# A change to a kernel

A Trainium2 kernel in raw Bass. Each change is traced through the code before it is run; then its result is given, and at the end why.

## The inputs

From the reference program:

~~~python
D_MODEL = 2048
BATCH = 1
SEQ = 256
DEPTH = 2
DEC_BATCH = 8
DEC_SEQ = 1
PAST_LEN = 2048
PAGE_SIZE = 128
N_EVEN = (DEPTH + 1) // 2
N_ODD = DEPTH // 2
HEAD_DIM = 128
H_A = D_MODEL // (2 * HEAD_DIM)
DK_A = HEAD_DIM
DV_A = HEAD_DIM
H_B = D_MODEL // (2 * HEAD_DIM)
DH_B = HEAD_DIM
MOBA_BLOCK = 256
MOBA_TOPK = 3
MOBA_QCHUNK = 16
ROT_DIM = DH_B // 4
ROPE_THETA = 500000.0
H_C = 8
DK_C = D_MODEL // H_C
DV_C = D_MODEL // H_C
RET_THETA = 10000.0
SCAN_CHUNK = 64
D_FF = 256 * ((8 * D_MODEL // 3 + 255) // 256)
CONV_W = 3
EPS = 1e-6
A_W = H_A * DK_A
B_W = H_B * DH_B
EVEN_IN = 4 * A_W + 3 * B_W
ODD_IN = 2 * H_C * DK_C + 2 * H_C * DV_C
PAGES_PER_BLOCK = MOBA_BLOCK // PAGE_SIZE
kernel_name = 'hgrn2_moba_retention_convffn_step'
_drawn_inputs = setup_inputs
def setup_inputs(seed: int = 0) -> dict:
    key = jax.random.key(seed)
    ks = jax.random.split(key, 24)
    f32 = jnp.float32
    n_pages = PAST_LEN // PAGE_SIZE
    used = DEC_BATCH * n_pages
    n_pool = used + max(1, used // 4)
    def nrm(k, shape, s):
        return jax.random.normal(k, shape, f32) * s
    perm = jax.random.permutation(ks[0], n_pool)
    page_table = perm[:used].reshape(DEC_BATCH, n_pages).astype(jnp.int32)
    return {
        'x_prompt': nrm(ks[1], (BATCH, SEQ, D_MODEL), 1.0),
        'x_sample': nrm(ks[2], (DEC_BATCH, DEC_SEQ, D_MODEL), 1.0),
        'cache_k': nrm(ks[3], (N_EVEN, n_pool, PAGE_SIZE, H_B, DH_B), 1.0),
        'cache_v': nrm(ks[4], (N_EVEN, n_pool, PAGE_SIZE, H_B, DH_B), 1.0),
        'page_table': page_table,
        'state_hgrn': nrm(ks[5], (N_EVEN, DEC_BATCH, H_A, DK_A, DV_A), 0.5),
        'state_ret': nrm(ks[6], (N_ODD, DEC_BATCH, H_C, DK_C, DV_C), 1.0),
        'state_conv': nrm(ks[7], (DEPTH, DEC_BATCH, CONV_W - 1, D_FF), 1.0),
        'norm_mix': 1.0 + nrm(ks[8], (DEPTH, D_MODEL), 0.05),
        'norm_ffn': 1.0 + nrm(ks[9], (DEPTH, D_MODEL), 0.05),
        'norm_final': 1.0 + nrm(ks[10], (D_MODEL,), 0.05),
        'w_in_even': nrm(ks[11], (N_EVEN, D_MODEL, EVEN_IN), D_MODEL ** -0.5),
        'w_out_even': nrm(ks[12], (N_EVEN, A_W + B_W, D_MODEL), (A_W + B_W) ** -0.5),
        'gn_hgrn': 1.0 + nrm(ks[13], (N_EVEN, A_W), 0.05),
        'lb_hgrn': nrm(ks[14], (N_EVEN, A_W), 0.5),
        'w_in_odd': nrm(ks[15], (N_ODD, D_MODEL, ODD_IN), D_MODEL ** -0.5),
        'w_out_odd': nrm(ks[16], (N_ODD, H_C * DV_C, D_MODEL), (H_C * DV_C) ** -0.5),
        'gn_ret': 1.0 + nrm(ks[17], (N_ODD, H_C * DV_C), 0.05),
        'w_ffn_in': nrm(ks[18], (DEPTH, D_MODEL, 2 * D_FF), D_MODEL ** -0.5),
        'conv_w': nrm(ks[19], (DEPTH, CONV_W, D_FF), CONV_W ** -0.5),
        'conv_b': nrm(ks[20], (DEPTH, D_FF), 0.01),
        'w_ffn_out': nrm(ks[21], (DEPTH, D_FF, D_MODEL), D_FF ** -0.5),
    }
def setup_inputs(seed=0):
    import zlib
    import numpy as np
    out = dict(_drawn_inputs(seed))
    spreads = {}
    factors = {'conv_b': 7.269}
    for name, (base, spread) in spreads.items():
        noise = np.random.default_rng([zlib.crc32(name.encode()), seed]).standard_normal(out[name].shape)
        drawn = base * np.exp(spread * noise) if base else spread * noise
        out[name] = jnp.asarray(drawn.astype(out[name].dtype))
    for name, factor in factors.items():
        out[name] = (out[name] * factor).astype(out[name].dtype)
    return out
~~~

## The kernel

This version passes the check below. Parts that the changes do not touch are left out, as marked.

~~~python
from contextlib import ExitStack
import numpy as np
import concourse.bass as bass
from concourse import mybir
F32 = mybir.dt.float32
F32R = mybir.dt.float32r
I32 = mybir.dt.int32
ALU = mybir.AluOpType
ACT = mybir.ActivationFunctionType
AX_X = mybir.AxisListType.X
P = 128
SEQ, DEC = 256, 8
TOK = SEQ + DEC
D_MODEL, D_FF = 2048, 5632
MT = D_MODEL // P
FT = D_FF // P
HEADS = 8
# ... lines 18 to 21 left out
CHUNK = 64
NCH = SEQ // CHUNK
LEVELS = 6
EPS = 1e-6
RK = 256
SLOTS = 8
UNIT = 4 * P
# ... lines 29 to 34 left out
V_GNH = 5 * MT
V_GNR = V_GNH + HEADS
# ... lines 37 to 39 left out
ZE = 7 * HEADS
Z_Q, Z_K, Z_V, Z_G = (2 * HEADS * n for n in range(4))
ZO = 8 * HEADS
class Steps:
    def __init__(self, sem, names):
        self.sem, self.names, self.K = sem, list(names), len(names)
        self.index = {n: k + 1 for k, n in enumerate(self.names)}
        assert len(self.index) == self.K
        self.next = 0
    def one(self, name):
        assert self.names[self.next % self.K] == name, (self.names[self.next % self.K], name)
        self.next += 1
        return 1
    def at(self, name, turn=0):
        return turn * self.K + self.index[name]
    def before(self, turn):
        return turn * self.K
class Phase:
    def __init__(self, kind, weights, first, tiles, ktu, src, t0):
        self.kind, self.w, self.first, self.n, self.ktu, self.src, self.t0 = kind, weights, first, tiles, ktu, src, t0
        self.u0 = 4 * t0
    def end(self):
        return self.t0 + self.n
def hybrid_step(nc, x_in, vecs, conv_state, w_even_in, w_even_out, w_odd_in, w_odd_out, w_f0_in, w_f0_o0, w_f0_o1,
# ... lines 64 to 67 left out
    with ctx:
        def sb(name, shape, dt=F32, stack=ctx):
            return stack.enter_context(nc.sbuf_tensor(name, shape, dt))
        def sem(name):
            return ctx.enter_context(nc.semaphore(name))
        raw = sb("raw", [P, SLOTS, UNIT])
        whi = sb("whi", [P, SLOTS, UNIT], F32R)
        wlo = sb("wlo", [P, SLOTS, UNIT], F32R)
        x = sb("x", [P, MT, TOK])
        hA = (sb("hA_hi", [P, MT, TOK], F32R), sb("hA_lo", [P, MT, TOK], F32R))
        vec = sb("vec", [P, V_ALL])
        rstd = sb("rstd", [P, TOK])
# ... lines 80 to 86 stand in the diff
            def se(name, shape, dt=F32):
                return sb(name, shape, dt, part)
            ze = se("ze", [P, ZE, TOK])
# ... lines 90 to 106 left out
            vs = se("vs", [P, HEADS, DEC])
# ... lines 108 to 124 left out
            with ExitStack() as sub:
# ... lines 126 to 129 left out
                t1 = sh("t1", [P, TOK])
                t2 = sh("t2", [P, TOK])
                lsg = sh("lsg", [P, TOK])
                ka = sh("ka", [P, TOK])
# ... lines 134 to 142 left out
                kv8 = sh("kv8", [8, 2 * P])
                qm = sh("qm", [P, 8, 8])
                so8 = sh("so8", [8, P])
# ... lines 146 to 152 left out
        with ExitStack() as part:
# ... lines 154 to 159 left out
            Sst = sq_("Sst", [P, NCH, P])
            S0 = sq_("S0", [P, DEC, P])
            vm8 = sq_("vm8", [8, 8, P])
            oT = sq_("oT", [P, TOK])
        with ExitStack() as part:
# ... lines 165 to 168 left out
            dmat = so("dmat", [P, 384])
# ... lines 170 to 173 left out
            r1 = so("r1", [P, TOK])
            r2 = so("r2", [P, TOK])
            qr = so("qr", [P, 2, TOK])
            kr = so("kr", [P, 2, TOK])
            vw = so("vw", [P, 2, TOK])
# ... lines 179 to 181 left out
            Sf = so("Sf", [P, 2, RK])
            R0 = so("R0", [P, 2, 2, 2, RK])
# ... lines 184 to 186 left out
            ro8 = so("ro8", [8, RK])
            roT = so("roT", [P, 2, TOK])
# ... lines 189 to 203 left out
        phases = []
# ... lines 205 to 207 left out
        E_IN = add("z_even", w_even_in, 0, ZE, 4, hA)
        E_OUT = add("out_norm_hB", w_even_out, 0, MT, 4, hA)
# ... lines 210 to 224 left out
        O_OUT = add("out_norm_hB", w_odd_out, 0, MT, 4, hA)
        F1 = ffn(w_f1_in, (w_f1_o0, w_f1_o1, w_f1_o2), "out_final")
        E_OUT.norm, F0[-1].norm, O_OUT.norm, F1[-1].norm = (1, V_FFN0), (2, V_MIX1), (3, V_FFN1), (4, V_FINAL)
        x_landed = sem("x_landed")
        const_landed = sem("const_landed")
# ... lines 230 to 238 stand in the diff
        ab_cleared = sem("ab_cleared")
        cst_landed, cout_stored = sem("cst_landed"), sem("cout_stored")
        RP = sem("rope_swapped")
        RV = Steps(sem("rope_vector"), ["cos", "sin", "add"])
# ... lines 243 to 246 left out
        kv_stored = sem("kv_stored")
        BV = Steps(sem("attn_vector"), ["masked", "max0", "max1", "negmax", "recip", "p0", "p1", "o_lo"])
        BA = Steps(sem("attn_scalar"), ["q", "v", "v_rows", "exp0", "exp1", "pT", "o_hi"])
        BP = Steps(sem("attn_tensor"), ["scores", "v_turned", "p_turned", "o"])
# ... lines 251 to 263 stand in the diff
        SV = Steps(sem("sel_vector"), SVn)
        SA = Steps(sem("sel_scalar"), ["own", "G", "exp", "oexp"])
        SP_ = Steps(sem("sel_tensor"), ["own", "gates", "mxT", "mxb", "den"])
        v_landed = [sem(f"v_landed{n}") for n in range(4)]
        v_used, v_saved = sem("v_used"), sem("v_saved")
        pb_ready, om_ready, o8_ready = sem("pb_ready"), sem("om_ready"), sem("o8_ready")
        TV = Steps(sem("tail_vector"), ["pv", "sum", "lo"])
        TA = Steps(sem("tail_scalar"), ["hi"])
# ... lines 272 to 282 stand in the diff
        consts = [(ident[:, :], c_ident), (eye8[:, :], c_eye8), (eye[:, :, :], c_eye), (cau[:, :], c_causal),
                  (ropeb[:, :, :], c_rope_b), (perm[:, :], c_perm)]
# ... lines 285 to 288 left out
        def tile(buf, t, a=0, b=TOK):
            return buf[:, bass.ds(t, 1), a:b].rearrange("p o n -> p (o n)")
        def col(t):
            return vec[:, bass.ds(t, 1)]
        ab_s = ab[:, PAD + SEQ:CONV_COLS].rearrange("p (b c) -> p b c", c=3)
        block = ctx.enter_context(nc.Block())
        @block.sync
# ... lines 296 to 318 stand in the diff
        @block.tensor
        def _(pe):
            mm, tr = nc.tensor.matmul, nc.tensor.transpose
            def stream_tile(p, i, j):
# ... lines 323 to 325 left out
                for k in range(4):
                    pe.wait_ge(lo_done, 8 * i + (p.u0 + 4 * j + k + 1))
                    for q in range(p.ktu):
                        kt, c = k * p.ktu + q, slice(q * P, (q + 1) * P)
                        hi, lo = whi[:, 4 * j + k, c], wlo[:, 4 * j + k, c]
                        first, last = kt == 0, kt == 4 * p.ktu - 1
# ... lines 332 to 353 left out
            def attention_head(h):
# ... lines 355 to 357 left out
                mm(m[0][:, P:384], qh[:, P:SEQ], tile(ze, h + Z_KB, 0, SEQ), start=False, stop=True,
                   skip_group_check=True).then_inc(BP.sem, BP.one("scores"))
# ... lines 360 to 367 left out
                mm(m[3][:, P:SEQ], vtok[:, 1, :], pT[:, SEQ:384], start=False, stop=True,
                   skip_group_check=True).then_inc(BP.sem, BP.one("o"))
            def hgrn_head(h):
# ... lines 371 to 394 left out
                pe.wait_ge(HV.sem, HV.at("s4", h))
# ... lines 396 to 403 left out
                pe.wait_ge(HV.sem, HV.at("qm", h))
                for k, w in enumerate("ab"):
                    mm(m[1 + k][:, :], kv8[:, 0:P], vm8[:, 4 * k:4 * k + 4, :], start=True, stop=True)\
                        .then_inc(HP.sem, HP.one(f"kv_{w}"))
                pe.wait_ge(HV.sem, HV.at(f"sn{DEC - 1}", h))
                for b in range(DEC):
# ... lines 410 to 416 stand in the diff
                pe.wait_ge(QV.sem, QV.before(h))
                pe.wait_ge(QV.sem, QV.at("kx2", h))
                for d in range(2):
                    mm(m[0][:, 0:SEQ], kr[:, d, 0:P], qr[:, d, 0:SEQ], start=(d == 0), stop=False, skip_group_check=True)
# ... lines 421 to 423 left out
                pe.wait_ge(QA.sem, QA.at("vw", h))
# ... lines 425 to 433 left out
                pe.wait_ge(QA.sem, QA.at("v_rows", h))
# ... lines 435 to 445 left out
                ins.then_inc(QP.sem, QP.one("sfin"))
# ... lines 447 to 451 left out
                for q in range(4):
                    pe.wait_ge(QV.sem, QV.at(f"vm{q}", h))
                    for d in range(2):
                        if q >= 1:
                            pe.wait_ge(QV.sem, QV.at(f"s{d}_{q - 1}", h))
                        mm(m[1 + d][:, :], rkv8[:, d * P:(d + 1) * P], rvm[:, :, :], start=True, stop=True)\
                            .then_inc(QP.sem, QP.one(f"kv{q}{d}"))
                    if q >= 1:
                        sample_out(q - 1)
                pe.wait_ge(QV.sem, QV.at("s1_3", h))
# ... lines 462 to 468 stand in the diff
                    ins = mm(m[2][:, 0:TOK], ones[:, :], roT[:, e, :], start=(e == 0), stop=(e == 1))
                ins.then_inc(QP.sem, QP.one("ssum"))
                pe.wait_ge(QA.sem, QA.at("square", h))
                for e in range(2):
                    ins = mm(m[3][:, 0:TOK], ones[:, :], kr[:, e, :], start=(e == 0), stop=(e == 1))
                ins.then_inc(QP.sem, QP.one("vsum"))
            def sample_out(q):
                for b in range(2):
                    for d in range(2):
                        ins = mm(m[0][0:8, 0:RK], rqm[:, d, 2 * q + b, :], R0[:, q % 2, b, d, :],
                                 start=(q == 0 and b == 0 and d == 0), stop=(q == 3 and b == 1 and d == 1))
# ... lines 480 to 486 stand in the diff
                stream_tile(E_IN, 0, j)
            stream(E_IN, 1, 4)
# ... lines 489 to 537 left out
            with pe.Fori(0, DEC) as b:
# ... lines 539 to 548 left out
                for h in range(HEADS):
                    ins = mm(m[2][:, h:h + 1], om[:, h * P:(h + 1) * P], ones[0:8, 0:1], start=(h == 0), stop=(h == HEADS - 1),
                             skip_group_check=True)
# ... lines 552 to 575 left out
        def _(act):
# ... lines 577 to 579 left out
            def hi_tile(p, i, j):
                for k in range(4):
                    if k % 2 == 0:
                        act.wait_ge(raw_landed[2 * j + k // 2], 16 * i + 16 * (p.u0 // 8 + 1))
                    if not (isinstance(i, int) and p.u0 + 8 * i == 0):
                        act.wait_ge(unit_used, 8 * i + (p.u0 + 4 * j + k + 1 - SLOTS))
# ... lines 586 to 594 stand in the diff
                    n, g = p.norm
                    act.wait_ge(tile_free, t + (p.t0 + 1))
                    if p.kind == "out_final":
                        act.wait_ge(NFV, t)
                        A(sq[:, :], tile(x, t), ACT.Square).then_inc(NFA, 1)
# ... lines 600 to 606 left out
                elif p.kind.startswith("ffn"):
                    pair = i + p.pair0
                    turn = pair + FT * p.layer
# ... lines 610 to 615 left out
                    A(sil[:, :], cv1[:, :], ACT.Silu).then_inc(FA.sem, FA.one("silu"))
# ... lines 617 to 633 left out
                A(vtok[:, :, :], m[1][:, 0:SEQ].rearrange("p (s e) -> p s e", s=2), ACT.Copy).then_inc(BA.sem, BA.one("v_rows"))
# ... lines 635 to 641 left out
                A(tile(hA[0], h + HEADS, 0, SEQ), m[3][:, 0:SEQ], ACT.Copy).then_inc(BA.sem, BA.one("o_hi"))
            def hgrn_head(h):
# ... lines 644 to 650 left out
                A(t1[:, :], t2[:, :], ACT.Ln, bias=1.0).then_inc(HA.sem, HA.one("ln"))
                act.wait_ge(HV.sem, HV.at("mxf", h))
                A(ka[:, :], t2[:, :], ACT.Exp, scale=-1.0).then_inc(HA.sem, HA.one("ka"))
# ... lines 654 to 659 left out
                A(hv[:, :, :], m[2][:, 0:SEQ].rearrange("p (s e) -> p s e", s=2), ACT.Copy).then_inc(HA.sem, HA.one("v_rows"))
# ... lines 661 to 668 left out
                A(kv8[:, :], m[0][0:8, 0:2 * P], ACT.Copy).then_inc(HA.sem, HA.one("kv8"))
                act.wait_ge(HP.sem, HP.at("so", h))
                A(so8[:, :], m[3][0:8, 0:P], ACT.Copy).then_inc(HA.sem, HA.one("so8"))
                A(oT[:, 0:SEQ], m[5][:, 0:SEQ], ACT.Copy).then_inc(HA.sem, HA.one("o_p"))
                act.wait_ge(HP.sem, HP.at("so_turned", h))
# ... lines 674 to 679 stand in the diff
                act.wait_ge(QV.sem, QV.before(h))
                act.wait_ge(QP.sem, QP.before(h))
                A(vw[:, :, :], zo[:, bass.ds(h * 2 + Z_V, 2), :], ACT.Copy).then_inc(QA.sem, QA.one("vw"))
                act.wait_ge(QP.sem, QP.at("v_turned", h))
                A(rv[:, :, :], m[1][:, :].rearrange("p (s e) -> p s e", s=2), ACT.Copy).then_inc(QA.sem, QA.one("v_rows"))
                act.wait_ge(QP.sem, QP.at("sfin", h))
                act.wait_ge(r_sf_stored, 16 * h)
                A(Sf[:, :, :], m[4][:, :].rearrange("p (d e) -> p d e", d=2), ACT.Copy).then_inc(QA.sem, QA.one("sfin"))
                act.wait_ge(QP.sem, QP.at("t8", h))
                A(rkv8[:, :], m[5][0:8, :], ACT.Copy).then_inc(QA.sem, QA.one("kv8"))
                act.wait_ge(QP.sem, QP.at("so", h))
                A(ro8[:, :], m[0][0:8, 0:RK], ACT.Copy).then_inc(QA.sem, QA.one("ro8"))
                A(roT[:, :, 0:SEQ], m[3][:, :].rearrange("p (e t) -> p e t", e=2), ACT.Copy).then_inc(QA.sem, QA.one("o_p"))
                act.wait_ge(QP.sem, QP.at("so_turned", h))
# ... lines 694 to 699 stand in the diff
            act.wait_ge(x_landed, 32)
            with act.Fori(0, MT) as t:
# ... lines 702 to 707 stand in the diff
                A(qm8[:, :], qt8[:, :], ACT.Copy, scale=eye8[:, bass.ds(b, 1)]).then_inc(q_picked, 1)
            def copy_query(b):
# ... lines 710 to 739 left out
            act.wait_ge(SV.sem, SV.at("vs"))
# ... lines 741 to 752 left out
            with act.Fori(0, DEC) as b:
                act.wait_ge(v_used, PAGES * b)
                A(Pb[:, :], S[:, bass.ds(b, 1), :, :].rearrange("p o g h -> p (o g h)"), ACT.Copy).then_inc(pb_ready, 1)
                act.wait_ge(o8_ready, b + 1)
                A(oS[:, :, bass.ds(b, 1)].rearrange("p h o -> p (h o)"), m[2][:, 0:HEADS], ACT.Copy).then_inc(v_saved, 1)
            act.wait_ge(TV.sem, TV.at("sum"))
            A(hA[0][:, HEADS:MT, SEQ:TOK], oS2[:, :, :], ACT.Copy).then_inc(TA.sem, TA.one("hi"))
# ... lines 760 to 770 stand in the diff
            act.wait_ge(tile_free, O_IN.end())
            with act.Fori(0, HEADS) as h:
                retention_head(h)
            act.wait_ge(QV.sem, QV.before(HEADS))
            act.wait_ge(r_s0_stored, 128 * HEADS)
# ... lines 776 to 787 stand in the diff
            def lo_tile(p, i, j):
                for k in range(4):
                    dve.wait_ge(hi_done, 8 * i + (p.u0 + 4 * j + k + 1))
                    n = p.ktu * P
                    v.tensor_tensor(wlo[:, 4 * j + k, 0:n], raw[:, 4 * j + k, 0:n], whi[:, 4 * j + k, 0:n].bitcast(F32),
# ... lines 793 to 797 left out
            def norm_tile(n, t, g, dst):
                dve.wait_ge(NA.sem, t * 2 + NA.at("hi", MT * n))
                v.scalar_tensor_tensor(out=tile(dst[1], t), in0=tile(x, t), scalar=col(t + g),
                                       in1=tile(dst[0], t).bitcast(F32), op0=ALU.mult, op1=ALU.subtract)\
                    .then_inc(NV.sem, NV.one("lo"))
                dve.wait_ge(NA.sem, t * 2 + NA.at("square", MT * n))
                dve.wait_ge(NV.sem, t * 2 + NV.at("lo", MT * n))
# ... lines 805 to 811 stand in the diff
                    dve.wait_ge(unit_used, 4 * t + (p.u0 + 4))
                bank = st[j]
                if p.kind.startswith("z_"):
                    v.tensor_tensor(tile(ze if p.kind == "z_even" else zo, t), bank[:, 0:TOK], rstd[:, :], ALU.mult)\
# ... lines 816 to 826 left out
                elif j == 0:
                    pair = i + p.pair0
                    turn = pair + FT * p.layer
# ... lines 830 to 844 left out
                else:
                    pair = i + p.pair0
                    turn = pair + FT * p.layer
                    dve.wait_ge(unit_used, 4 * t + (p.u0 + 4))
                    v.tensor_tensor(bt[:, :], bank[:, 0:TOK], rstd[:, :], ALU.mult).then_inc(tile_free, 1)
                    dve.wait_ge(FA.sem, FA.at("silu", turn))
# ... lines 851 to 854 left out
                    dst = hid1 if p.kind == "ffn_hid1" else hA
# ... lines 856 to 884 left out
                        v.tensor_tensor(z_, rt[:, 0, :], rt[:, 1, :], ALU.add).then_inc(RV.sem, RV.one("add"))
# ... lines 886 to 909 left out
                dve.wait_ge(BA.sem, BA.at("o_hi", h))
                v.tensor_tensor(tile(hA[1], h + HEADS, 0, SEQ), m[3][:, 0:SEQ], tile(hA[0], h + HEADS, 0, SEQ).bitcast(F32),
                                ALU.subtract).then_inc(BV.sem, BV.one("o_lo"))
            def hgrn_head(h):
                f = tile(ze, h + Z_FA)
                dve.wait_ge(HA.sem, HA.at("ln", h))
# ... lines 916 to 963 left out
                v.tensor_copy(Sst[:, 0, :], m[4][:, 0:P]).then_inc(HV.sem, HV.one("s1"))
# ... lines 965 to 969 left out
                dve.wait_ge(HA.sem, HA.at("kv8", h))
                v.tensor_tensor(vm8[:, :, :], kv8[:, None, P:2 * P].to_broadcast([8, 8, P]), eye8[:, :, None].to_broadcast([8, 8, P]),
                                ALU.mult).then_inc(HV.sem, HV.one("vm"))
                v.tensor_tensor(qm[:, :, :], ze[:, bass.ds(h + Z_QA, 1), SEQ:TOK].to_broadcast([P, 8, 8]), eye[:, :, :], ALU.mult)\
                    .then_inc(HV.sem, HV.one("qm"))
                dve.wait_ge(h_s0_landed, 16 * h + 16)
                for b in range(DEC):
                    if b % 4 == 0:
                        dve.wait_ge(HP.sem, HP.at("kv_a" if b == 0 else "kv_b", h))
                    v.scalar_tensor_tensor(out=S0[:, b, :], in0=S0[:, b, :], scalar=fg[:, b:b + 1],
                                           in1=m[1 + b // 4][:, (b % 4) * P:(b % 4 + 1) * P], op0=ALU.mult, op1=ALU.add)\
# ... lines 981 to 988 stand in the diff
                dve.wait_ge(HA.sem, HA.at("o_hi", h))
                v.tensor_tensor(tile(hA[1], h), t2[:, :], tile(hA[0], h).bitcast(F32), ALU.subtract).then_inc(HV.sem, HV.one("o_lo"))
# ... lines 991 to 1046 left out
            def retention_head(h):
# ... lines 1048 to 1074 left out
                ins.then_inc(QV.sem, QV.one("qm"))
                dve.wait_ge(QA.sem, QA.at("kv8", h))
                for q in range(4):
# ... lines 1078 to 1083 left out
                    for d in range(2):
                        dve.wait_ge(QP.sem, QP.at(f"kv{q}{d}", h))
                        v.scalar_tensor_tensor(out=R0[:, q % 2, :, d, :], in0=R0[:, q % 2, :, d, :], scalar=gam[:, bass.ds(h, 1)],
                                               in1=m[1 + d][:, :].rearrange("p (b e) -> p b e", b=2), op0=ALU.mult, op1=ALU.add)\
                            .then_inc(QV.sem, QV.one(f"s{d}_{q}"))
                dve.wait_ge(QP.sem, QP.at("ssum", h))
                v.tensor_scalar(r1[:, :], m[2][:, 0:TOK], 1.0 / RK, None, ALU.mult).then_inc(QV.sem, QV.one("mean"))
                dve.wait_ge(QV.sem, QV.at("mean", h))
                v.tensor_tensor(roT[:, :, :], roT[:, :, :], r1[:, None, :].to_broadcast([P, 2, TOK]), ALU.subtract)\
# ... lines 1093 to 1101 stand in the diff
                dve.wait_ge(QA.sem, QA.at("silu", h))
                v.tensor_tensor(qr[:, :, :], roT[:, :, :], vw[:, :, :], ALU.mult).then_inc(QV.sem, QV.one("gated"))
                dve.wait_ge(QA.sem, QA.at("o_hi", h))
# ... lines 1105 to 1111 stand in the diff
            with dve.Fori(0, MT) as t:
                norm_tile(0, t, V_MIX0, hA)
# ... lines 1114 to 1120 stand in the diff
                    evac(E_IN, i, j)
            dve.wait_ge(const_landed, 16 * N_CONST)
            dve.wait_ge(tile_free, HEADS)
# ... lines 1124 to 1155 left out
            v.tensor_copy(vs[:, :, :], ze[:, Z_VB:Z_VB + HEADS, SEQ:TOK]).then_inc(SV.sem, SV.one("vs"))
            dve.wait_ge(SV.sem, SV.at("vs"))
# ... lines 1158 to 1177 left out
            dve.wait_ge(TA.sem, TA.at("hi"))
            v.tensor_tensor(hA[1][:, HEADS:MT, SEQ:TOK], oS2[:, :, :], hA[0][:, HEADS:MT, SEQ:TOK].bitcast(F32), ALU.subtract)\
                .then_inc(TV.sem, TV.one("lo"))
            dve.wait_ge(kv_stored, 32)
            start_phase(E_OUT)
            body(E_OUT)
            turn_over(E_OUT, F0[0])
            def clear_pad(n):
# ... lines 1186 to 1199 stand in the diff
            dve.wait_ge(tile_free, O_IN.end())
            dve.wait_ge(oc_landed, 16 * 5)
            with dve.Fori(0, HEADS) as h:
                retention_head(h)
            dve.wait_ge(QV.sem, QV.before(HEADS))
            dve.wait_ge(QP.sem, QP.before(HEADS))
            dve.wait_ge(r_s0_stored, 128 * HEADS)
            dve.wait_ge(r_sf_stored, 16 * HEADS)
            start_phase(O_OUT)
# ... lines 1209 to 1233 stand in the diff
                if not first:
                    pool.wait_ge(used, b * PAGES + (g - 3))
                pool.dma_start(ring[:, g % 4, :], cache[bass.ds(page, 1), :, :].rearrange("o t n -> t (o n)"))\
# ... lines 1237 to 1245 left out
            pool.dma_start(vT_out, ze[:, Z_VB:Z_VB + HEADS, :]).then_inc(kv_stored, 16)
            pool.wait_ge(BV.sem, BV.before(HEADS))
            pool.wait_ge(BP.sem, BP.before(HEADS))
            pool.wait_ge(BA.sem, BA.before(HEADS))
            pool.wait_ge(SV.sem, SV.at("vs"))
# ... lines 1251 to 1266 stand in the diff
            pool.wait_ge(h_stored, 32 * HEADS)
            pool.dma_start(blk[:, :], c_blk).then_inc(sel_landed, 16)
            for g in range(PAGES):
                load_page(cache_v, vring, 0, g, v_landed, v_used, g < 4)
            with pool.Fori(1, DEC) as b:
                for g in range(PAGES):
                    load_page(cache_v, vring, b, g, v_landed, v_used, False)
# ... lines 1274 to 1327 stand in the diff
    return np.ascontiguousarray(w.reshape(2, k // 256, P, n // P, P).transpose(3, 0, 2, 1, 4)).reshape(n // P, 2, P, 2 * ktu * P)
def _columns(a):
# ... lines 1330 to 1375 left out
    A, B = 4 * HEADS * P, HEADS * P
# ... lines 1377 to 1414 left out
~~~

## The check

Each version is built for the chip and then run in the instruction-level simulator with its race detector on. The run must end, and the outputs must be finite and agree with the reference within bounds. A version can fail by a data race, a semaphore race, a deadlock, NaN or inf, wrong values, a read of memory that it has not written, or a refusal by the build. The simulator fills memory that was never written with NaN and refuses most reads of bytes that still belong to an earlier tile. The race detector takes semaphore waits and drains, with what follows from them, as order. Queue order serves between TensorE's matmuls and transposes, except in the row-tile case below; on another engine it does not order a compute instruction's write after an earlier compute instruction's read, whatever the distance. It also counts as data races, when nothing orders them, two engines on one PSUM bank and 32-partition quadrant, reads included; two matmuls from different row tiles of one tiling mode into one bank and quadrant; and two Pool instructions in which different Q7 cores both read or both write the same 16 partitions, the cores being counted from each operand's start partition. A wait on an engine's compute instruction covers its earlier compute instructions. Most reads of SBUF or PSUM bytes last written under another tensor's name are refused, padding included.

## Change 1, to the kernel above

~~~diff
--- before.py
+++ after.py
@@ -80,7 +80,7 @@
         acc = sb("acc", [P, TOK])
         sq = sb("sq", [P, TOK])
         var = sb("var", [P, TOK])
-        minus_half = sb("minus_half", [P, TOK])
+        root_tmp = sb("root_tmp", [P, TOK])
         ones = sb("ones", [P, P])
         ident = sb("ident", [P, P])
         with ExitStack() as part:
@@ -230,9 +230,11 @@
         raw_landed = [sem(f"raw_landed{n}") for n in range(SLOTS // 2)]
         hi_done, lo_done, unit_used, tile_free = sem("hi_done"), sem("lo_done"), sem("unit_used"), sem("tile_free")
         consts_set = sem("consts_set")
-        acc_cleared, norm_summed, var_ready, rstd_ready = sem("acc_cleared"), sem("norm_summed"), sem("var_ready"), sem("rstd_ready")
+        acc_cleared, norm_summed = sem("acc_cleared"), sem("norm_summed")
         NV = Steps(sem("norm_vector"), ["lo", "sum"])
-        NA = Steps(sem("norm_scalar"), ["hi", "square"])
+        NA = Steps(sem("norm_scalar"), ["square", "hi"])
+        IV = Steps(sem("root_vector"), ["var", "n1", "n2", "rstd"])
+        IA = Steps(sem("root_scalar"), ["ln", "rough"])
         FV = Steps(sem("ffn_vector"), ["a_prompt", "c1", "c2", "c3", "u_prompt", "u_sample", "hid_lo"])
         FA = Steps(sem("ffn_scalar"), ["history", "new_p", "new_s", "silu", "hid_hi"])
         y_ready, y_stored = sem("y_ready"), sem("y_stored")
@@ -251,13 +253,12 @@
         HV = Steps(sem("hgrn_vector"),
                    ["ls", "mxf", "g1", "sg", "i1", "ir", "va", "cum"] + [f"d{l}{s}" for l in range(LEVELS) for s in "lr"]
                    + ["qe0", "ke0", "pr0a", "pr0b", "att0", "qe1", "ke1", "pr1a", "pr1b", "att1", "dk", "kd", "qdec",
-                      "s1", "s2", "s3", "s4", "vm", "qm"] + [f"sn{b}" for b in range(DEC)] + ["var", "og", "gated", "o_lo"])
+                      "s1", "s2", "s3", "s4", "vm", "qm"] + [f"sn{b}" for b in range(DEC)] + ["var", "n1", "n2", "rstd", "og", "gated", "o_lo"])
         HA = Steps(sem("hgrn_scalar"),
                    ["abs", "exp", "ln", "ka", "fg", "eg", "ei", "levels", "v_rows", "dke", "k_rows", "ebl", "eb", "kv8", "so8",
-                    "o_p", "o_s", "square", "o_hi"])
+                    "o_p", "o_s", "square", "lnv", "rough", "o_hi"])
         HP = Steps(sem("hgrn_tensor"),
                    ["lev0", "lev1", "v_turned", "k_turned", "U", "o", "t8", "kv_a", "kv_b", "so", "so_turned", "ssum"])
-        h_rstd = sem("h_rstd")
         h_s0_landed, h_stored = sem("h_s0_landed"), sem("h_stored")
         SVn = (["qk", "vs", "clear_cmp", "rank0"] + [f"{w}{i}" for i in range(BLOCKS) for w in (("gt", "ge", "add") if 0 < i < BLOCKS - 1 else (("ge", "add") if i == 0 else ("gt", "add")))]
                + ["keep", "minus", "bias", "tmax", "rmax", "diag", "mxa", "shift", "oshift", "tsum", "den", "rden", "p", "po"])
@@ -272,11 +273,10 @@
         QV = Steps(sem("ret_vector"),
                    [f"{w}{s}" for w in "qk" for s in ("a", "b", "x1", "c", "d", "x2")]
                    + ["att", "k0", "k1", "qm"] + [f"{w}{q}" for q in range(4) for w in ("vm", "s0_", "s1_")]
-                   + ["mean", "oc", "var", "og", "gated", "o_lo"])
-        QA = Steps(sem("ret_scalar"), ["vw", "v_rows", "sfin", "kv8", "ro8", "o_p", "o_s", "square", "silu", "o_hi"])
+                   + ["mean", "oc", "var", "n1", "n2", "rstd", "og", "gated", "o_lo"])
+        QA = Steps(sem("ret_scalar"), ["vw", "v_rows", "sfin", "kv8", "ro8", "o_p", "o_s", "square", "lnv", "rough", "silu", "o_hi"])
         QP = Steps(sem("ret_tensor"), ["att", "v_turned", "k_turned", "o", "sfin", "t8"] + [f"kv{q}{d}" for q in range(4) for d in range(2)]
                    + ["so", "so_turned", "ssum", "vsum"])
-        r_rstd = sem("r_rstd")
         r_s0_landed, r_s0_stored, r_sf_stored, dm_landed = [sem("r_s0_landed0"), sem("r_s0_landed1")], sem("r_s0_stored"), sem("r_sf_stored"), sem("dm_landed")
         r_so = sem("ret_pairs_multiplied")
         NFV, NFA = sem("final_sum"), sem("final_square")
@@ -296,23 +296,64 @@
         def _(sp):
             sp.dma_start(x[:, :, :], x_in).then_inc(x_landed, 16)
             sp.dma_start(vec[:, :], vecs).then_inc(x_landed, 16)
-            def load_pair(p, i, peeled=False):
+            def hgrn_states():
+                sp.wait_ge(BV.sem, BV.before(HEADS))
+                sp.wait_ge(BP.sem, BP.before(HEADS))
+                sp.wait_ge(BA.sem, BA.before(HEADS))
+                sp.wait_ge(kv_stored, 32)
+                with sp.Fori(0, HEADS) as h:
+                    load = state_hgrn[:, bass.ds(h, 1), :, :].rearrange("b o d e -> d (b o) e")
+                    sp.wait_ge(h_stored, 32 * h)
+                    sp.wait_ge(HP.sem, HP.before(h))
+                    sp.dma_start(S0[:, :, :], load).then_inc(h_s0_landed, 16)
+                    sp.wait_ge(HV.sem, HV.at("s4", h))
+                    sp.dma_start(hgrn_p_out[bass.ds(h, 1), :, :].rearrange("o d e -> d (o e)"), Sst[:, NCH - 1, :]).then_inc(h_stored, 16)
+                    sp.wait_ge(HV.sem, HV.at(f"sn{DEC - 1}", h))
+                    sp.dma_start(hgrn_s_out[:, bass.ds(h, 1), :, :].rearrange("b o d e -> d (b o) e"), S0[:, :, :]).then_inc(h_stored, 16)
+            def retention_states():
+                with sp.Fori(0, HEADS) as h:
+                    sp.wait_ge(QV.sem, QV.before(h))
+                    sp.dma_start(dmat[:, :], c_decay[bass.ds(h, 1), :, :].rearrange("o p n -> p (o n)")).then_inc(dm_landed, 16)
+                    def load_state(q):
+                        for b in range(2):
+                            sp.dma_start(R0[:, q % 2, b, :, :],
+                                         state_ret[2 * q + b, bass.ds(h, 1), :, :].rearrange("o (d p) e -> p (o d) e", p=P))\
+                                .then_inc(r_s0_landed[q % 2], 16)
+                    sp.wait_ge(QP.sem, QP.before(h))
+                    sp.wait_ge(r_s0_stored, 128 * h)
+                    load_state(0)
+                    load_state(1)
+                    sp.wait_ge(QA.sem, QA.at("sfin", h))
+                    sp.dma_start(ret_p_out[bass.ds(h, 1), :, :].rearrange("o (d p) e -> p (o d) e", p=P), Sf[:, :, :])\
+                        .then_inc(r_sf_stored, 16)
+                    for q in range(4):
+                        sp.wait_ge(QV.sem, QV.at(f"s1_{q}", h))
+                        for b in range(2):
+                            sp.dma_start(ret_s_out[2 * q + b, bass.ds(h, 1), :, :].rearrange("o (d p) e -> p (o d) e", p=P),
+                                         R0[:, q % 2, b, :, :]).then_inc(r_s0_stored, 16)
+                        if q < 2:
+                            sp.wait_ge(r_s0_stored, 128 * h + 32 * (q + 1))
+                            sp.wait_ge(r_so, 3 * h + q + 1)
+                            load_state(q + 2)
+            def load_pair(p, i):
                 for half in range(4):
                     n = p.ktu * P
-                    src = p.w[bass.ds(p.first + 2 * i + half // 2, 1), half % 2, :, :].rearrange("o p n -> p (o n)")
-                    if not peeled:
-                        sp.wait_ge(lo_done, p.u0 + 8 * i + 2 * half + 2 - SLOTS)
-                    dst = raw[:, 2 * half:2 * half + 2, 0:n]
-                    sp.dma_start(dst, src.rearrange("p (s n) -> p s n", s=2)).then_inc(raw_landed[half], 16)
-            load_pair(phases[0], 0, peeled=True)
+                    row = i * 2 + (p.first + half // 2)
+                    if not (isinstance(i, int) and p is phases[0] and i == 0):
+                        row = row if isinstance(i, int) else sp.snap(row)
+                        sp.wait_ge(lo_done, i * 8 + (p.u0 + 2 * half + 2 - SLOTS))
+                    src = p.w[bass.ds(row, 1), half % 2, :, :].rearrange("o p (s n) -> p (o s) n", s=2)
+                    sp.dma_start(raw[:, 2 * half:2 * half + 2, 0:n], src).then_inc(raw_landed[half], 16)
             for p in phases:
-                with sp.Fori(1 if p is phases[0] else 0, p.n // 2) as i:
-                    for half in range(4):
-                        n = p.ktu * P
-                        row = sp.snap(i * 2 + (p.first + half // 2))
-                        sp.wait_ge(lo_done, i * 8 + (p.u0 + 2 * half + 2 - SLOTS))
-                        src = p.w[bass.ds(row, 1), half % 2, :, :].rearrange("o p (s n) -> p (o s) n", s=2)
-                        sp.dma_start(raw[:, 2 * half:2 * half + 2, 0:n], src).then_inc(raw_landed[half], 16)
+                peeled = p is E_IN or p is E_OUT or p is O_OUT
+                if peeled:
+                    load_pair(p, 0)
+                if p is E_OUT:
+                    hgrn_states()
+                if p is O_OUT:
+                    retention_states()
+                with sp.Fori(1 if peeled else 0, p.n // 2) as i:
+                    load_pair(p, i)
             sp.wait_ge(y_ready, MT)
             sp.dma_start(y_out, x[:, :, :]).then_inc(y_stored, 16)
             sp.wait_ge(y_stored, 16)
@@ -410,7 +451,7 @@
                     ins = mm(m[3][0:8, 0:P], qm[:, b, :], S0[:, b, :], start=(b == 0), stop=(b == DEC - 1))
                 ins.then_inc(HP.sem, HP.one("so"))
                 pe.wait_ge(HA.sem, HA.at("so8", h))
-                tr(m[4][:, 0:8], so8[:, :], ident[0:8, 0:8]).then_inc(HP.sem, HP.one("so_turned"))
+                mm(m[4][:, 0:8], so8[:, :], ident[0:8, 0:8], start=True, stop=True).then_inc(HP.sem, HP.one("so_turned"))
                 pe.wait_ge(HA.sem, HA.at("square", h))
                 mm(m[0][:, 0:TOK], ones[:, :], t1[:, :], start=True, stop=True).then_inc(HP.sem, HP.one("ssum"))
             def retention_head(h):
@@ -462,7 +503,8 @@
                 sample_out(3).then_inc(QP.sem, QP.one("so"))
                 pe.wait_ge(QA.sem, QA.at("ro8", h))
                 for e in range(2):
-                    ins = tr(m[1][:, e * 8:(e + 1) * 8], ro8[:, e * P:(e + 1) * P], ident[0:8, 0:8])
+                    ins = mm(m[1][:, e * 8:(e + 1) * 8], ro8[:, e * P:(e + 1) * P], ident[0:8, 0:8], start=(e == 0), stop=(e == 1),
+                             skip_group_check=True)
                 ins.then_inc(QP.sem, QP.one("so_turned"))
                 pe.wait_ge(QA.sem, QA.at("o_s", h))
                 for e in range(2):
@@ -480,7 +522,7 @@
                 if q < 3:
                     ins.then_inc(r_so, 1)
                 return ins
-            pe.wait_ge(consts_set, 2)
+            pe.wait_ge(consts_set, 1)
             pe.wait_ge(const_landed, 16 * N_CONST)
             norm_sum(0)
             for j in range(2):
@@ -586,9 +628,14 @@
                     n = p.ktu * P
                     A(whi[:, 4 * j + k, 0:n], raw[:, 4 * j + k, 0:n], ACT.Copy).then_inc(hi_done, 1)
             def norm_tile(n, t, g, dst):
-                A(tile(dst[0], t), tile(x, t), ACT.Copy, scale=col(t + g)).then_inc(NA.sem, NA.one("hi"))
                 act.wait_ge(NV.sem, t * 2 + NV.before(MT * n))
                 A(sq[:, :], tile(x, t), ACT.Square).then_inc(NA.sem, NA.one("square"))
+                A(tile(dst[0], t), tile(x, t), ACT.Copy, scale=col(t + g)).then_inc(NA.sem, NA.one("hi"))
+            def rough_root(n):
+                act.wait_ge(IV.sem, IV.at("var", n))
+                A(sq[:, :], var[:, :], ACT.Ln).then_inc(IA.sem, IA.one("ln"))
+                act.wait_ge(IA.sem, IA.at("ln", n))
+                A(rstd[:, :], sq[:, :], ACT.Exp, scale=-0.5).then_inc(IA.sem, IA.one("rough"))
             def evac(p, i, j):
                 t = 2 * i + j
                 if p.kind.startswith("out_"):
@@ -674,6 +721,10 @@
                 A(oT[:, SEQ:TOK], m[4][:, 0:8], ACT.Copy).then_inc(HA.sem, HA.one("o_s"))
                 act.wait_ge(HA.sem, HA.at("o_s", h))
                 A(t1[:, :], oT[:, :], ACT.Square).then_inc(HA.sem, HA.one("square"))
+                act.wait_ge(HV.sem, HV.at("var", h))
+                A(t2[:, :], lsg[:, :], ACT.Ln).then_inc(HA.sem, HA.one("lnv"))
+                act.wait_ge(HA.sem, HA.at("lnv", h))
+                A(t1[:, :], t2[:, :], ACT.Exp, scale=-0.5).then_inc(HA.sem, HA.one("rough"))
                 act.wait_ge(HV.sem, HV.at("gated", h))
                 A(tile(hA[0], h), t2[:, :], ACT.Copy).then_inc(HA.sem, HA.one("o_hi"))
             def retention_head(h):
@@ -694,6 +745,10 @@
                 A(roT[:, :, SEQ:TOK], m[1][:, 0:16].rearrange("p (e t) -> p e t", e=2), ACT.Copy).then_inc(QA.sem, QA.one("o_s"))
                 act.wait_ge(QV.sem, QV.at("oc", h))
                 A(kr[:, :, :], roT[:, :, :], ACT.Square).then_inc(QA.sem, QA.one("square"))
+                act.wait_ge(QV.sem, QV.at("var", h))
+                A(r1[:, :], r2[:, :], ACT.Ln).then_inc(QA.sem, QA.one("lnv"))
+                act.wait_ge(QA.sem, QA.at("lnv", h))
+                A(qr[:, 0, :], r1[:, :], ACT.Exp, scale=-0.5).then_inc(QA.sem, QA.one("rough"))
                 A(vw[:, :, :], zo[:, bass.ds(h * 2 + Z_G, 2), :], ACT.Silu).then_inc(QA.sem, QA.one("silu"))
                 act.wait_ge(QV.sem, QV.at("gated", h))
                 A(hA[0][:, bass.ds(h * 2, 2), :], qr[:, :, :], ACT.Copy).then_inc(QA.sem, QA.one("o_hi"))
@@ -702,6 +757,7 @@
                 norm_tile(0, t, V_MIX0, hA)
             for j in range(2):
                 hi_tile(E_IN, 0, j)
+            rough_root(0)
             act.wait_ge(const_landed, 16 * N_CONST)
             def pick_query(b):
                 act.wait_ge(q_spread, b)
@@ -760,11 +816,13 @@
             act.wait_ge(kv_stored, 32)
             body(E_OUT)
             turn_over(E_OUT, F0[0])
+            rough_root(1)
             for a, b in zip(F0, F0[1:] + [O_IN]):
                 if a is F0[0]:
                     act.wait_ge(cst_landed, 16)
                 body(a)
                 turn_over(a, b)
+            rough_root(2)
             act.wait_ge(cout_stored, 16)
             body(O_IN)
             turn_over(O_IN, O_OUT)
@@ -776,12 +834,13 @@
             act.wait_ge(r_sf_stored, 16 * HEADS)
             body(O_OUT)
             turn_over(O_OUT, F1[0])
+            rough_root(3)
             for a, b in zip(F1, F1[1:] + [None]):
                 if a is F1[0]:
                     act.wait_ge(cst_landed, 32)
                 body(a)
                 turn_over(a, b)
-            act.wait_ge(rstd_ready, 5)
+            rough_root(4)
         @block.vector
         def _(dve):
             v = nc.vector
@@ -805,7 +864,19 @@
                 v.tensor_tensor(acc[:, :], acc[:, :], sq[:, :], ALU.add).then_inc(NV.sem, NV.one("sum"))
             def norm_factor(n):
                 dve.wait_ge(norm_summed, n + 1)
-                v.tensor_scalar(var[:, :], m[5][:, 0:TOK], 1.0 / D_MODEL, EPS, ALU.mult, ALU.add).then_inc(var_ready, 1)
+                v.tensor_scalar(var[:, :], m[5][:, 0:TOK], 1.0 / D_MODEL, EPS, ALU.mult, ALU.add).then_inc(IV.sem, IV.one("var"))
+            def refine(root, square, a, b, count, steps, turn):
+                v.scalar_tensor_tensor(out=a, in0=square, scalar=-0.5, in1=root, op0=ALU.mult, op1=ALU.mult)\
+                    .then_inc(count.sem, count.one(steps[0]))
+                dve.wait_ge(count.sem, count.at(steps[0], turn))
+                v.tensor_tensor(b, a, root, ALU.mult).then_inc(count.sem, count.one(steps[1]))
+                dve.wait_ge(count.sem, count.at(steps[1], turn))
+                v.scalar_tensor_tensor(out=root, in0=b, scalar=1.5, in1=root, op0=ALU.add, op1=ALU.mult)\
+                    .then_inc(count.sem, count.one(steps[2]))
+            def norm_root(n):
+                dve.wait_ge(IA.sem, IA.at("rough", n))
+                refine(rstd[:, :], var[:, :], sq[:, :], root_tmp[:, :], IV, ("n1", "n2", "rstd"), n)
+                dve.wait_ge(IV.sem, IV.at("rstd", n))
             def evac(p, i, j):
                 t = 2 * i + j
                 if not p.kind.startswith("ffn") or j == 0:
@@ -981,8 +1052,10 @@
                         .then_inc(HV.sem, HV.one(f"sn{b}"))
                 dve.wait_ge(HP.sem, HP.at("ssum", h))
                 v.tensor_scalar(lsg[:, :], m[0][:, 0:TOK], 1.0 / P, EPS, ALU.mult, ALU.add).then_inc(HV.sem, HV.one("var"))
-                dve.wait_ge(h_rstd, h + 1)
-                v.scalar_tensor_tensor(out=t1[:, :], in0=oT[:, :], scalar=col(h + V_GNH), in1=lsg[:, :], op0=ALU.mult, op1=ALU.mult)\
+                dve.wait_ge(HA.sem, HA.at("rough", h))
+                refine(t1[:, :], lsg[:, :], t2[:, :], ka[:, :], HV, ("n1", "n2", "rstd"), h)
+                dve.wait_ge(HV.sem, HV.at("rstd", h))
+                v.scalar_tensor_tensor(out=t1[:, :], in0=oT[:, :], scalar=col(h + V_GNH), in1=t1[:, :], op0=ALU.mult, op1=ALU.mult)\
                     .then_inc(HV.sem, HV.one("og"))
                 dve.wait_ge(HV.sem, HV.at("og", h))
                 v.tensor_tensor(t2[:, :], t1[:, :], sg[:, :], ALU.mult).then_inc(HV.sem, HV.one("gated"))
@@ -1093,9 +1166,11 @@
                     .then_inc(QV.sem, QV.one("oc"))
                 dve.wait_ge(QP.sem, QP.at("vsum", h))
                 v.tensor_scalar(r2[:, :], m[3][:, 0:TOK], 1.0 / RK, EPS, ALU.mult, ALU.add).then_inc(QV.sem, QV.one("var"))
-                dve.wait_ge(r_rstd, h + 1)
+                dve.wait_ge(QA.sem, QA.at("rough", h))
+                refine(qr[:, 0, :], r2[:, :], r1[:, :], qr[:, 1, :], QV, ("n1", "n2", "rstd"), h)
+                dve.wait_ge(QV.sem, QV.at("rstd", h))
                 for e in range(2):
-                    ins = v.scalar_tensor_tensor(out=roT[:, e, :], in0=roT[:, e, :], scalar=col(h * 2 + (V_GNR + e)), in1=r1[:, :],
+                    ins = v.scalar_tensor_tensor(out=roT[:, e, :], in0=roT[:, e, :], scalar=col(h * 2 + (V_GNR + e)), in1=qr[:, 0, :],
                                                  op0=ALU.mult, op1=ALU.mult)
                 ins.then_inc(QV.sem, QV.one("og"))
                 dve.wait_ge(QV.sem, QV.at("og", h))
@@ -1105,7 +1180,6 @@
                 v.tensor_tensor(hA[1][:, bass.ds(h * 2, 2), :], qr[:, :, :], hA[0][:, bass.ds(h * 2, 2), :].bitcast(F32), ALU.subtract)\
                     .then_inc(QV.sem, QV.one("o_lo"))
             v.memset(ones[:, :], 1.0).then_inc(consts_set, 1)
-            v.memset(minus_half[:, :], -0.5).then_inc(consts_set, 1)
             clear_sum(0)
             dve.wait_ge(acc_cleared, 1)
             dve.wait_ge(x_landed, 32)
@@ -1114,7 +1188,7 @@
             norm_factor(0)
             for j in range(2):
                 lo_tile(E_IN, 0, j)
-            dve.wait_ge(rstd_ready, 1)
+            norm_root(0)
             with dve.Fori(0, 4) as i:
                 for j in range(2):
                     lo_tile(E_IN, i + 1, j)
@@ -1186,14 +1260,14 @@
                 v.memset(ab[:, 0:PAD], 0.0).then_inc(ab_cleared, 1)
                 dve.wait_ge(ab_cleared, n)
             norm_factor(1)
-            dve.wait_ge(rstd_ready, 2)
+            norm_root(1)
             clear_pad(1)
             for a, b in zip(F0, F0[1:] + [O_IN]):
                 start_phase(a)
                 body(a)
                 turn_over(a, b)
             norm_factor(2)
-            dve.wait_ge(rstd_ready, 3)
+            norm_root(2)
             dve.wait_ge(cout_stored, 16)
             body(O_IN)
             turn_over(O_IN, O_OUT)
@@ -1209,25 +1283,20 @@
             body(O_OUT)
             turn_over(O_OUT, F1[0])
             norm_factor(3)
-            dve.wait_ge(rstd_ready, 4)
+            norm_root(3)
             clear_pad(2)
             for a, b in zip(F1, F1[1:] + [None]):
                 start_phase(a)
                 body(a)
                 turn_over(a, b)
             norm_factor(4)
-            dve.wait_ge(rstd_ready, 5)
+            norm_root(4)
             with dve.Fori(0, MT) as t:
                 v.scalar_tensor_tensor(out=tile(x, t), in0=tile(x, t), scalar=col(t + V_FINAL), in1=rstd[:, :],
                                        op0=ALU.mult, op1=ALU.mult).then_inc(y_ready, 1)
         @block.gpsimd
         def _(pool):
-            def inverse_root(dst, src, done):
-                return nc.gpsimd.tensor_tensor(dst, src, minus_half[:, :], ALU.pow).then_inc(done, 1)
             pool.dma_start(pt[:, :], page_table).then_inc(pt_landed, 16)
-            pool.wait_ge(consts_set, 2)
-            pool.wait_ge(var_ready, 1)
-            inverse_root(rstd[:, :], var[:, :], rstd_ready)
             pool.wait_ge(pt_landed, 16)
             def load_page(cache, ring, b, g, landed, used, first):
                 page = pool.snap(pool.value_load(pt[0:1, bass.ds(b * PAGES + g, 1)], min_val=0, max_val=cache.shape[0] - 1))
@@ -1251,16 +1320,6 @@
             pool.wait_ge(kv_stored, 32)
             pool.dma_start(levm[:, :, :], c_level).then_inc(hc_landed, 16)
             pool.dma_start(reset[:, :], c_reset).then_inc(hc_landed, 16)
-            with pool.Fori(0, HEADS) as h:
-                pool.wait_ge(h_stored, 32 * h)
-                pool.wait_ge(HP.sem, HP.before(h))
-                pool.dma_start(S0[:, :, :], state_hgrn[:, bass.ds(h, 1), :, :].rearrange("b o d e -> d (b o) e")).then_inc(h_s0_landed, 16)
-                pool.wait_ge(HV.sem, HV.at("s4", h))
-                pool.dma_start(hgrn_p_out[bass.ds(h, 1), :, :].rearrange("o d e -> d (o e)"), Sst[:, NCH - 1, :]).then_inc(h_stored, 16)
-                pool.wait_ge(HV.sem, HV.at(f"sn{DEC - 1}", h))
-                pool.dma_start(hgrn_s_out[:, bass.ds(h, 1), :, :].rearrange("b o d e -> d (b o) e"), S0[:, :, :]).then_inc(h_stored, 16)
-                pool.wait_ge(HV.sem, HV.at("var", h))
-                inverse_root(lsg[:, :], lsg[:, :], h_rstd)
             pool.wait_ge(HV.sem, HV.before(HEADS))
             pool.wait_ge(HP.sem, HP.before(HEADS))
             pool.wait_ge(HA.sem, HA.before(HEADS))
@@ -1274,54 +1333,21 @@
             pool.wait_ge(TV.sem, TV.before(1))
             pool.wait_ge(kv_stored, 32)
             pool.dma_start(cst[:, :, :], conv_state[0]).then_inc(cst_landed, 16)
-            pool.wait_ge(var_ready, 2)
-            inverse_root(rstd[:, :], var[:, :], rstd_ready)
             pool.wait_ge(FA.sem, FA.before(FT))
             pool.dma_start(conv_out[0], cout[:, :, :]).then_inc(cout_stored, 16)
-            pool.wait_ge(var_ready, 3)
-            inverse_root(rstd[:, :], var[:, :], rstd_ready)
             pool.wait_ge(cout_stored, 16)
             pool.wait_ge(FV.sem, FV.before(FT))
             for dst, src in ((ropec[:, :, :], c_rope_c), (sdec[:, :, :], c_sdec), (gam[:, :], c_gamma), (reye8[:, :], c_eye8),
                              (reye[:, :, :], c_eye)):
                 pool.dma_start(dst, src).then_inc(oc_landed, 16)
-            with pool.Fori(0, HEADS) as h:
-                pool.wait_ge(QV.sem, QV.before(h))
-                pool.dma_start(dmat[:, :], c_decay[bass.ds(h, 1), :, :].rearrange("o p n -> p (o n)")).then_inc(dm_landed, 16)
-                def load_state(q):
-                    for b in range(2):
-                        pool.dma_start(R0[:, q % 2, b, :, :],
-                                       state_ret[2 * q + b, bass.ds(h, 1), :, :].rearrange("o (d p) e -> p (o d) e", p=P))\
-                            .then_inc(r_s0_landed[q % 2], 16)
-                pool.wait_ge(QP.sem, QP.before(h))
-                pool.wait_ge(r_s0_stored, 128 * h)
-                load_state(0)
-                load_state(1)
-                pool.wait_ge(QA.sem, QA.at("sfin", h))
-                pool.dma_start(ret_p_out[bass.ds(h, 1), :, :].rearrange("o (d p) e -> p (o d) e", p=P), Sf[:, :, :]).then_inc(r_sf_stored, 16)
-                for q in range(4):
-                    pool.wait_ge(QV.sem, QV.at(f"s1_{q}", h))
-                    for b in range(2):
-                        pool.dma_start(ret_s_out[2 * q + b, bass.ds(h, 1), :, :].rearrange("o (d p) e -> p (o d) e", p=P),
-                                       R0[:, q % 2, b, :, :]).then_inc(r_s0_stored, 16)
-                    if q < 2:
-                        pool.wait_ge(r_s0_stored, 128 * h + 32 * (q + 1))
-                        pool.wait_ge(r_so, 3 * h + q + 1)
-                        load_state(q + 2)
-                pool.wait_ge(QV.sem, QV.at("var", h))
-                inverse_root(r1[:, :], r2[:, :], r_rstd)
             pool.wait_ge(QA.sem, QA.before(HEADS))
             pool.wait_ge(QV.sem, QV.before(HEADS))
             pool.wait_ge(QP.sem, QP.before(HEADS))
             pool.wait_ge(r_s0_stored, 128 * HEADS)
             pool.wait_ge(r_sf_stored, 16 * HEADS)
             pool.dma_start(cst[:, :, :], conv_state[1]).then_inc(cst_landed, 16)
-            pool.wait_ge(var_ready, 4)
-            inverse_root(rstd[:, :], var[:, :], rstd_ready)
             pool.wait_ge(FA.sem, FA.before(2 * FT))
             pool.dma_start(conv_out[1], cout[:, :, :]).then_inc(cout_stored, 16)
-            pool.wait_ge(var_ready, 5)
-            inverse_root(rstd[:, :], var[:, :], rstd_ready)
             pool.wait_ge(cout_stored, 32)
 def _tiles(w, ktu):
     k, n = w.shape
~~~

### Trace

1. Hunks in order.
- `minus_half` becomes `root_tmp`, same size.
- Counters: `var_ready`, `rstd_ready`, `h_rstd`, `r_rstd` go; `IV`, `IA` come; NA is reordered; HV, HA, QV, QA gain steps.
- SP: `hgrn_states` and `retention_states` are moved in from Pool, and `load_pair` is rewritten.
- PE: two transposes become matmuls, and `consts_set` is awaited at 1.
- ACT: `rough_root` and Ln/Exp per head.
- DVE: `refine` and `norm_root`; waits on the old semaphores go.
- Pool: all `inverse_root` calls and both state loops go.

2. `consts_set`: one memset remains, "ones", and PE waits for 1. The `-0.5` memset goes with its readers. Closed.

3. NA: ACT now issues square (1), then hi (2). For n=0, t=0 DVE waits for `NA.at("hi", 0)` = 2, then 1; at t=15 it waits for 32, then 31. ACT's Square waits for NV at 2t, the previous tile's sum, which protects `sq`. Closed.

4. Norm root. Turn n of IV is var=4n+1, n1=4n+2, n2=4n+3, rstd=4n+4. ACT waits for 4n+1, writes `sq`, waits for `ln` at 2n+1, and writes `rstd`. Could `sq` still be read by DVE's `acc` add? That add precedes var on DVE and the wait on var covers it. DVE's n1 overwrites `sq` after `IA.at("rough", n)`, so after Exp read it. n2 writes `root_tmp`; its last reader was the previous turn's rstd, waited for by `dve.wait_ge(IV.sem, IV.at("rstd", n))`. The in-place write of `rstd` waits for n2. ACT's next Square into `sq` follows `act.wait_ge(tile_free, ...)`, an increment from DVE after the refinement. Closed.

5. Arithmetic: a = -0.5·v·r, b = -0.5·v·r², root = (b+1.5)·r, which is the Newton step for v^-1/2. One step squares the small relative error of Exp(-0.5·Ln v). EPS keeps v positive. The values hold.

6. Could `rough_root` block ACT? In turn 1 ACT finishes `turn_over(E_OUT, F0[0])` first, so the tiles it owes DVE precede its wait. DVE reaches `norm_factor(1)` after its own turn-over. Turns 2, 3 and 4 have the same placement. In turn 0 ACT has converted the two first tiles and DVE computes var before its `lo_tile` calls. No cycle appears.

7. HGRN root: root=`t1`, square=`lsg`, a=`t2`, b=`ka`. `t1` is PE's operand for ssum; var follows `HP.at("ssum", h)`, and ACT waits for var. The earlier ACT reads of `t2` precede "square", which PE awaited before ssum. `ka` is overwritten by n2: its readers on PE precede ssum, ACT's write of it precedes rough, and its readers on DVE precede var. The next head's Exp into `ka` waits for `mxf` of turn h+1, after the refinement on DVE. og reads and writes `t1` after rstd; gated overwrites `t2` after og. Closed.

8. Retention root: root=`qr[:, 0]`, a=`r1`, b=`qr[:, 1]`. PE's reads of `qr` precede vsum, and var waits for vsum. `r1` was read by oc, before var. og takes `qr[:, 0]` after rstd, and gated overwrites `qr` after og. Closed.

9. New matmuls: lhsT `so8` [8,128] with rhs the 8x8 identity gives [128,8], the transpose. In `m[1]`, e=0 starts and clears the bank's bits, so e=1 without start overwrites its own columns 8:16. The Trainium skill's PSUM page states that a matmul without `first_mm` overwrites where the bit is clear. Closed.

10. Weight stream. E_IN pair 0 has no wait. For E_OUT, t0=56 and u0=224; `load_pair(p, 0)` waits for lo_done 218, 220, 222, 224, all from E_IN. The loop starts at 1, so row is 2i+half//2 as before. F0 starts at 0. The pair needed by the turn-over is loaded before `hgrn_states()`. SP then waits on per-head counts that need no further weights. No deadlock.

11. Retention states on SP. At h=0 the waits QV.before(0), QP.before(0) and r_s0_stored 0 are free. Pool used to come here after `cout_stored` 16 and `FV.before(FT)`. Does SP have a substitute? `load_pair(O_OUT, 0)` at half 3 waits for lo_done = u0 of O_OUT, the last unit of O_IN. DVE issues those after `dve.wait_ge(cout_stored, 16)` and the FFN body. The substitute orders the reuse by `dmat` and `R0`. Stores: q=0 waits for 128h+32, q=1 for 128h+64, each with no later store in flight. Closed.

12. HGRN states on SP. The removed Pool loop stood behind these waits: BV, BP and BA before(HEADS), `pool.wait_ge(SV.sem, SV.at("vs"))`, and kv_stored 32. The SP copy has BV, BP, BA and `kv_stored` 32, but no SV wait. What did it protect? DVE issues `v.tensor_copy(vs[:, :, :], ze[:, Z_VB:Z_VB + HEADS, SEQ:TOK])` with that increment.
`Sst`, `S0`, `vm8` and `oT` come from a second `with ExitStack() as part:` at the indentation of the one that holds `ze`, so they reuse bytes of that part. The offset lies in lines left out. The waits on attention and on `kv_stored` (the stores from `ze`, V_B included) before the load of `S0` indicate that its bytes are the attention half of `ze`. Copying V_B's sample columns into `vs` fits that: they are saved before being overwritten. ACT has `act.wait_ge(SV.sem, SV.at("vs"))` too, and DVE waits for its own copy at once.

13. Can another SP wait cover "vs"? At h=0 `h_stored` ≥ 0 and `HP.before(0)` = 0 pass. `kv_stored` is raised by Pool's DMAs, which only read `ze`. lo_done 224 shows that E_IN's conversion ended, not the copy. BV at 8·HEADS = 64 covers DVE instructions up to the last attention head. If the attention loop lies in the lines before the copy, as the separate SV wait on Pool suggests, "qk" and "vs" come after BV reaches 64. The DMA `sp.dma_start(S0[:, :, :], load)` may then write while DVE still reads `ze`. The attention loop's exact place is left out, so this is strongly indicated but not proved.

14. Pool's remainder: `h_stored` 32·HEADS still precedes the `blk` load, and SP supplies 32 per head. The `cst` and `conv_out` transfers keep their waits. Closed.

15. Weighing. The arithmetic, the in-place refinements, the matmul transposes and the weight stream close. One open access remains: the first load of `S0` on SP, which lost `SV.at("vs")` and meets no replacement in the printed lines. If its bytes meet the sample columns of `ze` read by "qk" or "vs", the detector reports unordered accesses, a data race at h=0. The forecast is that race. The chance of passing rests on the unprinted offset and loop order.

Verdict before the run: it fails with a data race (chance of passing: 36 in 100).

### Result

The version failed with a data race.

~~~text
RaceCondition: Single-core race (core 0)
WRITE(S0) without proper synchronization with prior op READ(ze) which is DVE instruction #2495, but this WRITE is only synchronized with DVE instructions through #2494. The current op is SDMA packets on HWDGE queue of SP (qSPDynamicHW) engines 0,1,2,3,4,5,6,7,8,9,10,11,12,13,14,15 (#118 on engine 0).
Prior Instruction I-7463 : DVE TensorTensor wait:S[attn_vector]>=64 out=[dt.float32@qk_set:[[64, 128], [1, 64]]] in=[dt.float32@ze_set+256:[[14784, 128], [264, 8], [1, 8]], dt.float32@ze_set+2368:[[14784, 128], [264, 8], [1, 8]]] op=AluOpType.mult  update:S[sel_vector]++1
Current Instruction I-128 :  SP DMACopy out=[dt.float32@S0_set:[[1024, 128], [128, 8], [1, 128]], R64[SP_bcreg0_lo:SP_bcreg0_hi]] in=[dt.float32@in_state_hgrn_set:R[SP_tmp_126][[128, 128], [131072, 8], [1, 128]], R64[SP_bcreg0_lo:SP_bcreg0_hi]] queue=qSPDynamicHW mode=Copy oob_is_err=True cce_op=AluOpType.bypass single_packet=False ant_dge_precooked=True  update:S[h_s0_landed]+=16
~~~

## Trying a fix

Steps 12 and 13 found it: DVE #2495 is the `sel_vector` multiply "qk", reading `ze`, while SP's BV wait of 64 ends at #2494. The load of `S0` needs `SV.at("vs")` on SP; it covers "qk" and the copy into `vs`.

~~~diff
--- before.py
+++ after.py
@@ -301,4 +301,5 @@
                 sp.wait_ge(BP.sem, BP.before(HEADS))
                 sp.wait_ge(BA.sem, BA.before(HEADS))
+                sp.wait_ge(SV.sem, SV.at("vs"))
                 sp.wait_ge(kv_stored, 32)
                 with sp.Fori(0, HEADS) as h:
~~~

The count 2 of `SV` covers both DVE reads before any load of `S0`, as it did on Pool. No count or buffer changes. SP has already queued the first pair of E_OUT, and Pool had the same wait ahead of the same loop, so a deadlock is unlikely. The remaining risk is a second race hidden by the first, where Pool's earlier left-out waits ordered something that SP does not know, or in the moved retention loop. That risk is moderate. Chance of passing: 84 in 100.

The patched version passed the check.

The run confirms the cause and the forecast: with SP held until "vs", no race or deadlock appears, so neither the feared second race nor one in the retention loop exists for the detector. The patched version was not run on a chip. The patch cures the fault. It keeps the whole change. The message names only "qk"; whether `S0` also meets the columns copied into `vs` rests on left-out lines.

## Why change 1 failed

The check takes semaphore waits and drains, with what follows from them, as order. Before the change Pool issued the loads itself and passed the SV wait ahead of its loop; its queue kept that wait when the loop left. The Trainium skill's page "Trainium Architecture — The Big Picture" calls unsynchronised concurrent access to the same memory a real hazard, so a chip could load state over columns still being read. How often is not known, as nothing was run there.

The trace in hindsight. The forecast was right. Steps 12 and 13 decided it. Step 12 argued mainly from V_B and `vs`; the message names "qk", which step 13 listed beside "vs". The overlap of `S0` with `ze` and the place of the attention loop rested on left-out lines; the message bears out both, through the pair it names and through the wait that the reader itself carries. Recounted: lo_done 218 to 224, SV "qk" 1 and "vs" 2, and the retention store waits 128h+32 and 128h+64 all hold. The patched version keeps the refinements, matmul transposes and weight stream and passes, which supports steps 4 to 11.

To carry over. When DMAs move to another engine's queue, list every wait the old queue had passed before them, not only those inside the moved loop. For a buffer that reuses another's bytes, find the last readers and writers of those bytes and the wait, direct or through others, that covers each.
